# Reworked start-up of the first two projection units: product order, operand preparation, slot numbering, split first loads and spread cache copies

A Trainium2 kernel in Tile, reviewed for correctness before it was run.

## The reference

~~~python
import jax, jax.numpy as jnp
from jax import lax
import numpy as np
D_MODEL = 2048
BATCH = 1
SEQ = 1024
DEPTH = 1
DEC_BATCH = 8
DEC_SEQ = 8
PAST_LEN = 8192
PAGE_SIZE = 128
D_CONV = D_MODEL // 2
CONV_W = 3
HEAD_DIM = 64
D_ATTN = D_MODEL // 2
N_HEADS = D_ATTN // HEAD_DIM
N_KV_HEADS = N_HEADS // 4
GROUP = N_HEADS // N_KV_HEADS
D_KV = N_KV_HEADS * HEAD_DIM
WINDOW = 128
BLOCK = WINDOW
LN_EPS = 1e-5
ALPHA = (2 * DEPTH) ** 0.25
BETA = (8 * DEPTH) ** -0.25
NEG = -1e30
SPLIT_SIZES = (D_CONV, D_CONV, D_CONV, D_CONV, D_ATTN, D_KV, D_KV, D_ATTN, D_MODEL, D_MODEL)
D_IN_TOTAL = sum(SPLIT_SIZES)
SPLIT_OFFSETS = tuple(int(o) for o in np.cumsum(SPLIT_SIZES)[:-1])
kernel_name = "hybrid_shortconv_swa_sink_alibi_deepnorm_step"
def layer_norm(x, g, b):
    xf = x.astype(jnp.float32)
    mu = jnp.mean(xf, axis=-1, keepdims=True)
    var = jnp.mean(jnp.square(xf - mu), axis=-1, keepdims=True)
    y = (xf - mu) * lax.rsqrt(var + LN_EPS) * g.astype(jnp.float32) + b.astype(jnp.float32)
    return y.astype(x.dtype)
def alibi_slopes():
    h = jnp.arange(1, N_HEADS + 1, dtype=jnp.float32)
    return (2.0 ** (-8.0 * h / N_HEADS)).reshape(N_KV_HEADS, GROUP)
def short_conv(u, prev, conv_w):
    L = u.shape[1]
    u_pad = jnp.concatenate([prev.astype(u.dtype), u], axis=1)
    y = conv_w[0] * u_pad[:, 0:L]
    for tap in range(1, CONV_W):
        y = y + conv_w[tap] * u_pad[:, tap:tap + L]
    return y, u_pad[:, -(CONV_W - 1):]
def sink_window_attend(q, k, v, delta, valid, sinks):
    s = jnp.einsum('...qkgd,...skd->...kgqs', q.astype(jnp.float32), k.astype(jnp.float32)) * (HEAD_DIM ** -0.5)
    s = s - alibi_slopes()[:, :, None, None] * delta
    s = jnp.where(valid, s, NEG)
    sink = sinks.astype(jnp.float32).reshape(N_KV_HEADS, GROUP)[:, :, None, None]
    m = jnp.maximum(jnp.max(s, axis=-1, keepdims=True), sink)
    p = jnp.exp(s - m)
    denom = jnp.sum(p, axis=-1, keepdims=True) + jnp.exp(sink - m)
    o = jnp.einsum('...kgqs,...skd->...qkgd', p / denom, v.astype(jnp.float32))
    return o.astype(q.dtype)
def prompt_window_attention(q, k, v, sinks):
    b, L = q.shape[0], q.shape[1]
    nb = L // BLOCK
    qb = q.reshape(b, nb, BLOCK, N_KV_HEADS, GROUP, HEAD_DIM)
    kb = k.reshape(b, nb, BLOCK, N_KV_HEADS, HEAD_DIM)
    vb = v.reshape(b, nb, BLOCK, N_KV_HEADS, HEAD_DIM)
    def band(t):
        prev = jnp.concatenate([jnp.zeros_like(t[:, :1]), t[:, :-1]], axis=1)
        return jnp.concatenate([prev, t], axis=2)
    i = jnp.arange(BLOCK)[:, None]
    j = jnp.arange(2 * BLOCK)[None, :]
    delta = BLOCK + i - j
    blk = jnp.arange(nb)[:, None, None]
    valid = (delta >= 0) & (delta <= WINDOW) & ((blk > 0) | (j >= BLOCK))
    o = sink_window_attend(qb, band(kb), band(vb), delta.astype(jnp.float32),
                           valid[:, None, None], sinks)
    return o.reshape(b, L, D_ATTN), k[:, -WINDOW:], v[:, -WINDOW:]
def sample_window_attention(q, k, v, sinks, cache_k, cache_v):
    b, lq = q.shape[0], q.shape[1]
    k_all = jnp.concatenate([cache_k.astype(k.dtype), k], axis=1)
    v_all = jnp.concatenate([cache_v.astype(v.dtype), v], axis=1)
    i = jnp.arange(lq)[:, None]
    j = jnp.arange(WINDOW + lq)[None, :]
    delta = WINDOW + i - j
    valid = (delta >= 0) & (delta <= WINDOW)
    o = sink_window_attend(q, k_all, v_all, delta.astype(jnp.float32), valid, sinks)
    return o.reshape(b, lq, D_ATTN), k_all[:, -WINDOW:], v_all[:, -WINDOW:]
def hybrid_layer(x, conv_prev, attend_fn, w_in, conv_w, w_conv_out, w_attn_out, w_out, ln_g, ln_b):
    bsz, L, _ = x.shape
    proj = jnp.einsum('bld,de->ble', x, w_in)
    gb, gc, h, z_c, q, k, v, z_a, gate_c, gate_a = jnp.split(proj, SPLIT_OFFSETS, axis=-1)
    conv_out, conv_state = short_conv(gc * h, conv_prev, conv_w)
    y_c = jax.nn.silu(z_c) * gb * conv_out
    q = q.reshape(bsz, L, N_KV_HEADS, GROUP, HEAD_DIM)
    k = k.reshape(bsz, L, N_KV_HEADS, HEAD_DIM)
    v = v.reshape(bsz, L, N_KV_HEADS, HEAD_DIM)
    o, k_state, v_state = attend_fn(q, k, v)
    y_a = jax.nn.silu(z_a) * o
    merged = (jax.nn.sigmoid(gate_c) * jnp.einsum('blc,cd->bld', y_c, w_conv_out)
              + jax.nn.sigmoid(gate_a) * jnp.einsum('bla,ad->bld', y_a, w_attn_out))
    out = jnp.einsum('bld,de->ble', merged, w_out)
    y = layer_norm(ALPHA * x + out, ln_g, ln_b)
    return y, k_state, v_state, conv_state
def setup_inputs(seed: int = 0) -> dict:
    key = jax.random.key(seed)
    ks = jax.random.split(key, 16)
    f32 = jnp.float32
    col_scale = jnp.asarray(np.concatenate([
        np.full(D_CONV, 1.0), np.full(D_CONV, 1.0), np.full(D_CONV, BETA), np.full(D_CONV, 1.0),
        np.full(D_ATTN, 1.0), np.full(D_KV, 1.0), np.full(D_KV, BETA), np.full(D_ATTN, 1.0),
        np.full(D_MODEL, 1.0), np.full(D_MODEL, 1.0)]).astype(np.float32))
    x_prompt = jax.random.normal(ks[0], (BATCH, SEQ, D_MODEL), f32)
    x_sample = jax.random.normal(ks[1], (DEC_BATCH, DEC_SEQ, D_MODEL), f32)
    cache_k = jax.random.normal(ks[2], (DEPTH, DEC_BATCH, WINDOW, N_KV_HEADS, HEAD_DIM), f32)
    cache_v = jax.random.normal(ks[3], (DEPTH, DEC_BATCH, WINDOW, N_KV_HEADS, HEAD_DIM), f32) * BETA
    state_conv = jax.random.normal(ks[4], (DEPTH, DEC_BATCH, CONV_W - 1, D_CONV), f32) * BETA
    w_in = jax.random.normal(ks[5], (DEPTH, D_MODEL, D_IN_TOTAL), f32) * (D_MODEL ** -0.5) * col_scale
    conv_w = jax.random.normal(ks[6], (DEPTH, CONV_W, D_CONV), f32) * (CONV_W ** -0.5)
    attn_sinks = jax.random.normal(ks[7], (DEPTH, N_HEADS), f32) * 0.5
    w_conv_out = jax.random.normal(ks[8], (DEPTH, D_CONV, D_MODEL), f32) * (D_CONV ** -0.5) * BETA
    w_attn_out = jax.random.normal(ks[9], (DEPTH, D_ATTN, D_MODEL), f32) * (D_ATTN ** -0.5) * BETA
    w_out = jax.random.normal(ks[10], (DEPTH, D_MODEL, D_MODEL), f32) * (D_MODEL ** -0.5) * BETA
    ln_g = 1.0 + 0.02 * jax.random.normal(ks[11], (DEPTH, D_MODEL), f32)
    ln_b = 0.02 * jax.random.normal(ks[12], (DEPTH, D_MODEL), f32)
    return {"x_prompt": x_prompt, "x_sample": x_sample, "cache_k": cache_k, "cache_v": cache_v,
            "state_conv": state_conv, "w_in": w_in, "conv_w": conv_w, "attn_sinks": attn_sinks,
            "w_conv_out": w_conv_out, "w_attn_out": w_attn_out, "w_out": w_out,
            "ln_g": ln_g, "ln_b": ln_b}
def reference(x_prompt, x_sample, cache_k, cache_v, state_conv, w_in, conv_w, attn_sinks,
              w_conv_out, w_attn_out, w_out, ln_g, ln_b):
    xp, xs = x_prompt, x_sample
    kp_l, vp_l, cp_l, ks_l, vs_l, cs_l = [], [], [], [], [], []
    for l in range(DEPTH):
        sinks = attn_sinks[l]
        conv_zero = jnp.zeros((xp.shape[0], CONV_W - 1, D_CONV), xp.dtype)
        xp, kp, vp, cp = hybrid_layer(
            xp, conv_zero,
            lambda q, k, v, s_=sinks: prompt_window_attention(q, k, v, s_),
            w_in[l], conv_w[l], w_conv_out[l], w_attn_out[l], w_out[l], ln_g[l], ln_b[l])
        ck, cv = cache_k[l], cache_v[l]
        xs, k_s, v_s, c_s = hybrid_layer(
            xs, state_conv[l],
            lambda q, k, v, s_=sinks, ck_=ck, cv_=cv: sample_window_attention(q, k, v, s_, ck_, cv_),
            w_in[l], conv_w[l], w_conv_out[l], w_attn_out[l], w_out[l], ln_g[l], ln_b[l])
        kp_l.append(kp); vp_l.append(vp); cp_l.append(cp)
        ks_l.append(k_s); vs_l.append(v_s); cs_l.append(c_s)
    k_prompt = jnp.stack(kp_l)
    v_prompt = jnp.stack(vp_l)
    conv_prompt = jnp.stack(cp_l)
    k_sample = jnp.stack(ks_l)
    v_sample = jnp.stack(vs_l)
    conv_sample = jnp.stack(cs_l)
    return (xp, xs, k_prompt, v_prompt, conv_prompt, k_sample, v_sample, conv_sample)
_drawn_inputs = setup_inputs
def setup_inputs(seed=0):
    import zlib
    import numpy as np
    out = dict(_drawn_inputs(seed))
    spreads = {}
    factors = {'state_conv': 2.753,
     'attn_sinks': 46.628,
     'w_attn_out': 3.226,
     'ln_g': 8.428,
     'ln_b': 8.437}
    for name, (base, spread) in spreads.items():
        noise = np.random.default_rng([zlib.crc32(name.encode()), seed]).standard_normal(out[name].shape)
        drawn = base * np.exp(spread * noise) if base else spread * noise
        out[name] = __import__('jax').numpy.asarray(drawn.astype(out[name].dtype))
    for name, factor in factors.items():
        out[name] = (out[name] * factor).astype(out[name].dtype)
    return out
~~~

## The kernel before

This version passed the check below.

Parts that the change does not touch are left out, as marked.

~~~python
from contextlib import ExitStack
import numpy as np
import concourse.bass as bass
import concourse.tile as tile
from concourse import mybir
from concourse._compat import with_exitstack
F32 = mybir.dt.float32
F32R = mybir.dt.float32r
AF = mybir.ActivationFunctionType
ALU = mybir.AluOpType
AX = mybir.AxisListType
PSUM = bass.MemoryType.PSUM
DRAM = bass.MemoryType.DRAM
P = 128
D = 2048
KT = D // P
NS, ST = 8, 8
TS = NS * ST
SEQ = 1024
T = TS + SEQ
HALF = T // 2
CH = HALF // 2
NB = SEQ // P
WIN = 128
HD = 64
GB0, GC0, H0, ZC0, Q0, K0, V0, ZA0, GTC0, GTA0 = 0, 8, 16, 24, 32, 40, 42, 44, 52, 68
PAIRS = (
# ... lines 28 to 32 left out
KV, QZ, GT, CV = 0, 2, 10, 26
GROUPS = ((0, 576), (576, 512))
ALPHA = 2.0 ** 0.25
LN_EPS = 1e-5
QSCALE = HD ** -0.5
NX = 28
SLOTS = 36
WARM = 2
STEP = 14
SLOPES = [float(np.float32(2.0 ** (-8.0 * h / 16))) for h in range(1, 17)]
@with_exitstack
def tile_hybrid_step(
    ctx: ExitStack,
    tc: tile.TileContext,
    xt, x_p, x_s, win, wc, wa, wo, conv_w, state, ckt, ck, cv, sinks, ln_g, ln_b,
    ident_d, delta_d, sbias_d,
    y_p, y_s, k_p, v_p, conv_p, k_s, v_s, conv_s,
):
    nc = tc.nc
    def pool(name, bufs=1, space=None, stack=None, side=None):
        kw = {} if space is None else {"space": space}
        if side is not None:
            kw["side"] = side
        if space is not DRAM:
            kw["reuse_waits"] = "tile"
        return (stack or ctx).enter_context(tc.tile_pool(name=name, bufs=bufs, **kw))
# ... lines 59 to 61 left out
    def dram(name, shape, dt=F32):
        return dpool.tile(shape, dt, name=name, tag=name)
    pd = [dram(f"pd{i}", [P, 2, T]) for i in range(len(PAIRS))]
    yd = [dram(f"yd{k}", [P, T]) for k in range(KT)]
    sgd = [dram(f"sgd{d}", [P, 2, T]) for d in range(KT)]
# ... lines 67 to 72 left out
    class InOrder:
        def __init__(self, engine):
            self.engine, self.last = engine, None
        def __getattr__(self, name):
            f = getattr(self.engine, name)
            def issue(*args, **kw):
# ... lines 79 to 81 left out
                for ins in traced[n:]:
                    if ins.engine != first.ins.engine:
                        continue
                    if self.last is not None:
                        tc.add_manual_dep(
# ... lines 87 to 90 left out
                    self.last = ins
                return first
            return issue
    te, ve, se, dq = (InOrder(e) for e in (nc.tensor, nc.vector, nc.scalar, nc.sync))
    agenda = {}
    line = []
    clock = [0]
    pieces = [1]
    def at(step, what):
        assert step > clock[0]
        agenda.setdefault(step, []).append(what)
    def after(groups, what):
        at(clock[0] + groups, what)
    def tick():
        clock[0] += 1
        for what in agenda.pop(clock[0], ()):
            what()
        for _ in range(pieces[0]):
            if line:
                line.pop(0)()
    PS = {}
    banks_st = ExitStack()
    turn_of_sum = [0]
    def sums(name):
        r = turn_of_sum[0]
        turn_of_sum[0] += 1
        return [
            PS["ps"].tile([P, 2, 512], F32, name=f"{name}{s}", tag=f"sum{(r + i) % 3}", bufs=1)
            for i, s in enumerate("acb")
        ]
    def aux(name):
        return PS["ps"].tile([P, 512], F32, name=name, tag="ax", bufs=2)
    eps = cpool.tile([P, 1], F32, name="eps")
    ve.memset(eps, LN_EPS)
    ring = [pool("ring"), None]
    turn_of = [0]
    units = ExitStack()
    upool = pool("units", stack=units)
    def slot(shape, dt, name):
        i = turn_of[0] % (NX if ring[1] is None else SLOTS)
        turn_of[0] += 1
        full = ring[i >= NX].tile([P, T], dt, name=name, tag=f"slot{i}")
        return full[:, : shape[0] * shape[1]].rearrange("p (a b) -> p a b", a=shape[0])
    class Operands:
        def __init__(self, stage, name, sources):
            self.stage, self.name, self.sources = stage, name, sources
            self.x = [[None] * 4 for _ in range(7)]
            self.placed = [0] * 7
            self.leaves = None
            self.kept = None
        def load(self, r, c, tag):
            out = []
            for k, src in enumerate(self.sources):
                t = self.stage.tile([P, HALF], F32, name=f"x{tag}{self.name}{k}{r}{c}", tag=f"x{tag}{k}")
                dq.dma_start(t, src[r][:, c * HALF : (c + 1) * HALF])
                out.append(t)
            return out
        def load_all(self, between):
            self.b11 = self.load(0, 0, "a")
            between()
            self.b21 = self.load(1, 0, "d")
            between()
            self.t2 = self.load(1, 1, "c")
            self.t3 = self.load(0, 1, "b")
        def combine(self, k):
            line.append(lambda: ve.tensor_sub(self.t3[k], self.t2[k], self.t3[k]))
            line.append(lambda: ve.tensor_add(self.t2[k], self.t3[k], self.b11[k]))
        def spill(self, tiles, name):
            for k in range(4):
                dq.dma_start(self.kept[name][k], tiles[k])
        def fetch(self, name, tag):
            out = []
            for k in range(4):
                t = self.stage.tile([P, HALF], F32, name=f"x{tag}{self.name}{k}{name}", tag=f"x{tag}{k}")
                dq.dma_start(t, self.kept[name][k])
                out.append(t)
            return out
        def begin(self, gap, wait):
            self.kept = {n: [dram(f"x{n}{self.name}{k}", [P, HALF]) for k in range(4)] for n in ("t1", "p4")}
            parts = {}
            def part(r, c, tag):
                parts[tag] = self.load(r, c, tag)
            for i, what in enumerate(((0, 1, "b"), (1, 1, "c"), (0, 0, "a"), (1, 0, "d"))):
                after(1 + gap * i, lambda what=what: part(*what))
            def one(op, out, x, y, k):
                op(parts[out][k], parts[x][k], parts[y][k])
            def rows():
                self.spill(parts["d"], "p4")
                self.t3, self.t2 = parts["b"], parts["a"]
                self.b11 = self.load(0, 0, "c")
                self.b21 = self.load(1, 0, "d")
            todo = []
            for op, out, x, y in (
                (ve.tensor_sub, "b", "c", "b"), (ve.tensor_add, "a", "b", "a"),
                (ve.tensor_sub, "c", "c", "a"), (ve.tensor_sub, "d", "d", "a"),
            ):
                todo += [lambda a=(op, out, x, y, k): one(*a) for k in range(4)]
                if out == "c":
                    todo.append(lambda: self.spill(parts["c"], "t1"))
            for n, what in enumerate(todo + [rows]):
                after(wait + 2 * n, what)
        def put(self, i, before=None):
            pair = [None] * 4
            src = lambda k: (
                lambda: self.b11, lambda: self.b21, lambda: self.t2, lambda: self.t3,
                lambda: self.t1 if self.kept else self.t3, lambda: self.p4 if self.kept else self.b21,
                lambda: self.b22,
            )[i]()[k]
            def high(k):
                o = pair[k] = slot([2, HALF], F32R, f"x{self.name}{i}_{k}")
                se.copy(o[:, 0], src(k))
            def low(k):
                o = pair[k]
                ve.tensor_sub(o[:, 1], src(k), o[:, 0].bitcast(F32))
                self.x[i][k] = o
                self.placed[i] += 1
            def piece(k):
                if not self.kept:
                    if k < 4:
                        high(k)
                    if k:
                        low(k - 1)
                    return
                for n in {0: (0, 1), 1: (2,), 2: (3,)}.get(k, ()):
                    high(n)
                if k:
                    low(k - 1)
            def t1(k):
                ve.tensor_sub(self.t3[k], self.b22[k], self.t2[k])
            def p4(k):
                ve.tensor_sub(self.b21[k], self.b21[k], self.t2[k])
            def again():
                if self.kept and i == 0:
                    self.t1 = self.fetch("t1", "c")
                if self.kept and i == 1:
                    self.p4 = self.fetch("p4", "d")
                if i == 2:
                    self.b22 = self.load(1, 1, "a")
            for k in range(5):
                if k < 4 and before:
                    before(k)
                if k < 4 and i in (4, 5) and not self.kept:
                    line.append(lambda k=k: (t1, p4)[i - 4](k))
                line.append(lambda k=k: piece(k))
            line.append(again)
        def need(self, i):
            while self.placed[i] < 4:
                line.pop(0)()
    class Unit:
        ACC = (0, 1, 0, 2, 0, 2, 0)
        FRESH = (True, True, False, True, False, False, False)
        TAKE = (
            (0, 0, 0, True), (0, 0, 1, False), (1, 0, 0, True), (1, 1, 2, True),
            (1, 1, 0, False), (1, 0, 2, False), (0, 1, 0, True),
        )
        def __init__(self, name, src, ops, add=None, begin=None, taken=None, end=None):
            self.name, self.src, self.ops, self.add = name, src, ops, add
            self.begin, self.taken, self.end = begin, taken, end
            self.raw = self.c = self.accs = self.s = None
            self.w = {}
            self.loads_next = 0
        def load(self):
            self.raw = upool.tile([P, 4, 512], F32, name=f"wr{self.name}", tag="wr", bufs=2)
            dq.dma_start(self.raw.rearrange("p a b -> p (a b)"), self.src)
        def room(self):
            self.c = upool.tile([P, 2, T], F32, name=f"c{self.name}", tag="c", bufs=2)
            if self.add is not None:
                dq.dma_start(self.c, self.add)
        def sums(self, i):
            a11, a21, a12, a22 = (self.raw[:, q] for q in range(4))
            if i == 2:
                if self.s is None:
                    self.s = upool.tile([P, 2, 512], F32, name=f"ws{self.name}", tag="ws", bufs=1)
                ve.tensor_add(self.s[:, 0], a21, a22)
                ve.tensor_sub(self.s[:, 1], self.s[:, 0], a11)
            if i == 3:
                ve.tensor_sub(a21, a11, a21)
            if i == 6:
                ve.tensor_sub(a12, a12, self.s[:, 1])
        def high(self, i):
            a11, a21, a12, a22 = (self.raw[:, q] for q in range(4))
            w = wpool.tile([P, 2, 512], F32R, name=f"w{self.name}_{i}", tag="w", bufs=5)
            src = (a11, a12, self.s and self.s[:, 1], a21, self.s and self.s[:, 0], a22, a12)[i]
            se.copy(w[:, 0], src)
            self.w[i] = (w, src)
        def low(self, i):
            w, src = self.w[i]
            ve.tensor_sub(w[:, 1], src, w[:, 0].bitcast(F32))
        def products(self, i, k):
            w, xo = self.w[i][0], self.ops.x[i][k]
            acc = self.accs[self.ACC[i]]
            ks = slice(k * P, (k + 1) * P)
            first, last = self.FRESH[i] and k == 0, k == 3
            for wi, xi in ((0, 0), (0, 1), (1, 0)):
                for h in range(2):
                    te.matmul(
                        acc[:, h, :CH], w[:, wi, ks], xo[:, xi, h * CH : (h + 1) * CH],
                        start=first and wi == 0 and xi == 0, stop=last and wi == 1,
                        skip_group_check=not self.FRESH[i],
                    )
        def take(self, i):
            f, h, a, fresh = self.TAKE[i]
            dst = self.c[:, f, h * HALF : (h + 1) * HALF].rearrange("p (a b) -> p a b", a=2)
            val = self.accs[a][:, :, :CH]
            if fresh and self.add is None:
                se.copy(dst, val)
            else:
                ve.tensor_add(dst, dst, val)
            if self.taken:
                self.taken(self, i)
    def run(stream, ahead):
        order = list(dict.fromkeys(u for u, _ in stream))
        after_unit = dict(zip(order, order[1:] + [None]))
        made, summed = [0], [0]
        pending = [None]
        def settle():
            if pending[0]:
                u, i = pending[0]
                pending[0] = None
                u.take(i)
                if i == 6 and u.end:
                    u.end(u.c)
        def make_sums(upto):
            while summed[0] < min(upto, len(stream)):
                u, i = stream[summed[0]]
                u.sums(i)
                summed[0] += 1
        def make_high(upto, limit):
            todo = []
            while made[0] < min(upto, len(stream)) and len(todo) < limit:
                u, i = stream[made[0]]
                make_sums(made[0] + 1)
                u.high(i)
                todo.append((u, i))
                made[0] += 1
            return todo
        for g, (u, i) in enumerate(stream):
            if i == 0:
                if u.begin:
                    settle()
                    u.begin()
                if u.raw is None:
                    u.load()
                if u.c is None:
                    u.room()
                if u.accs is None:
                    u.accs = sums(f"ps{u.name}")
            u.ops.need(i)
            todo = make_high(g + 1, 9)
            for v, n in todo:
                v.low(n)
            nxt = after_unit[u]
            for k in range(4):
# ... lines 344 to 346 left out
                if k == 1:
                    todo = make_high(g + 1 + ahead(g), 2)
                if k == 2 and nxt and i == u.loads_next and nxt.raw is None:
                    nxt.load()
                if k == 2 and nxt and i == 4 and nxt.c is None:
                    nxt.room()
                if k == 3:
                    for v, n in todo:
                        v.low(n)
                    if g >= 14:
                        make_sums(g + 2 + ahead(g))
                tick()
            pending[0] = (u, i)
            if u.ops.leaves and u.ops.leaves[0] is u:
                u.ops.leaves[1].put(i)
        settle()
    stage_st = ExitStack()
    stage = pool("stage", stack=stage_st, side="right")
    x0 = Operands(stage, "a", [(xt[k], xt[k + 8]) for k in range(4)])
    first = ExitStack()
    ps0 = pool("ps0", space=PSUM, stack=first)
    fpool = pool("first", stack=first, side="right")
    acc = [ps0.tile([P, 2, 512], F32, name=f"first{i}", tag=f"first{i}") for i in range(4)]
    idle = fpool.tile([P, 2, 512], F32, name="idle", tag="idle")
    ve.memset(idle, 0.0)
    for i in range(WARM):
        te.matmul(acc[0][:, 0], idle[:, 0, 0:P], idle[:, 0], start=True, stop=True)
    both = [
        Unit(f"a{p}", win[p, 0], x0, end=lambda c, p=p: dq.dma_start(pd[p], c)) for p in range(2)
    ]
    rest = iter(both)
    x0.load_all(lambda: next(rest).load())
    for p, u in enumerate(both):
        u.accs = (acc[2 * p], acc[2 * p + 1], acc[2 * p + 1])
    both[1].loads_next = 5
    both[1].s = fpool.tile([P, 2, 512], F32, name="wsa1", tag="idle")
    x0.put(0)
    x0.put(1)
    def others():
        x0.put(2, x0.combine)
        for i in range(3, 7):
            x0.put(i)
    at(10, others)
    stream = [(u, i) for u in both for i in range(2)] + [(u, i) for i in range(2, 7) for u in both]
    pieces[0] = 2
    def one_by_one():
        first.close()
        PS["ps"] = pool("ps", space=PSUM, stack=banks_st)
        pieces[0] = 1
    def ahead(g):
        return min(g + 1, 3, 13 - g) if g < 13 else 3
    x1 = Operands(stage, "b", [(xt[k], xt[k + 8]) for k in range(4, 8)])
    def copies():
        for old, dst in ((ck, k_s), (cv, v_s)):
            dq.dma_start(dst[:, : WIN - ST, :], old[:, ST:, :])
    todo = []
    for p in range(2, len(PAIRS)):
        todo.append(Unit(
            f"a{p}", win[p, 0], x0,
            begin={2: one_by_one, 4: copies, 37: lambda: x1.begin(8, 50)}.get(p),
            end=lambda c, p=p: dq.dma_start(pd[p], c),
        ))
    x0.leaves = (todo[-1], x1)
    keep = ExitStack()
    late = {}
    pools = {}
    def open_keep():
        kpool = pools["keep"] = pool("keep", stack=keep)
        for name, shape in (
            ("ident", [P, P]), ("delta", [P, 2 * P]), ("sink", [P, 16]), ("nsink", [P, 16]),
            ("ssink", [32, 4]), ("nssink", [32, 4]), ("cw", [P, 8, 3]), ("stt", [P, 8, 16]),
            ("qkvs", [P, 12, TS]), ("szs", [P, 8, TS]), ("klast", [P, 2, P]), ("vlast", [P, 2, P]),
            ("ulast", [P, 8, 18]),
        ):
            late[name] = kpool.tile(shape, F32, name=name)
# ... lines 422 to 426 left out
        ] + [(late["cw"], conv_w), (late["stt"], state)]
        for n, (dst, src) in enumerate(loads):
            after(7 + 2 * n, lambda dst=dst, src=src: dq.dma_start(dst, src))
        def negate():
            ve.tensor_scalar(late["nsink"], late["sink"], -1.0, None, op0=ALU.mult)
            ve.tensor_scalar(late["nssink"], late["ssink"], -1.0, None, op0=ALU.mult)
        after(30, negate)
    def keys_values(i, c):
        sp = pools["heads"]
        qkvs, klast, vlast, ident = (late[n] for n in ("qkvs", "klast", "vlast", "ident"))
        def keys(e):
            t = sp.tile([P, SEQ], F32R, name=f"ks{i}_{e}", tag="ha")
            src = c[64 * e : 64 * e + 64, 0, TS:]
            se.copy(t[0:64], src)
            def low(h):
                s = slice(h * 512, h * 512 + 512)
                ve.tensor_sub(t[64:128, s], src[:, s], t[0:64, s].bitcast(F32))
            after(2, lambda: low(0))
            after(3, lambda: low(1))
            after(4, lambda: dq.dma_start(ksd[2 * i + e], t.bitcast(F32)))
        stage = sp.tile([P, SEQ], F32, name=f"vst{i}", tag="hb")
        def rest():
            se.copy(stage, c[:, 1, TS:])
            se.copy(qkvs[:, 8 + i, :], c[:, 0, 0:TS])
            se.copy(klast[:, i, :], c[:, 0, T - P :])
            se.copy(qkvs[:, 10 + i, :], c[:, 1, 0:TS])
        def blocks(b0):
            t = aux(f"pv{i}_{b0}")
            for b in range(4):
                te.transpose(
                    t[:, b * P : (b + 1) * P], stage[:, (b0 + b) * P : (b0 + b + 1) * P], ident
                )
            vc = sp.tile([P, 2, 4, P], F32R, name=f"vc{i}_{b0}", tag="hc")
            tv = t.rearrange("p (b e d) -> p e b d", b=4, e=2)
            def high():
                for e in range(2):
                    se.copy(vc[:, e, :, 0:64], tv[:, e])
                if b0:
                    se.copy(vlast[:, i, :], t[:, 3 * P :])
            def low():
                for e in range(2):
                    ve.tensor_sub(vc[:, e, :, 64:128], tv[:, e], vc[:, e, :, 0:64].bitcast(F32))
                    dq.dma_start(vcd[2 * i + e][:, b0 : b0 + 4, :], vc[:, e].bitcast(F32))
            after(1, high)
            after(3, low)
        after(1, lambda: keys(0))
        after(4, rest)
        after(6, lambda: keys(1))
        after(9, lambda: blocks(0))
        after(14, lambda: blocks(4))
    def queries(j, c):
        sp = pools["heads"]
        q = [sp.tile([P, SEQ], F32R, name=f"q{h}{j}", tag=f"h{h}") for h in "ab"]
        sz = sp.tile([P, T], F32, name=f"sz{j}", tag="hc")
        src = c[:, 0, TS:]
        def high():
            se.mul(q[0], src, QSCALE)
            se.mul(late["qkvs"][:, j, :], c[:, 0, 0:TS], QSCALE)
        def low(h):
            s = slice(h * 512, h * 512 + 512)
            ve.scalar_tensor_tensor(
                q[1][:, s], src[:, s], QSCALE, q[0][:, s].bitcast(F32), op0=ALU.mult, op1=ALU.subtract
            )
        def store(hl):
# ... lines 491 to 495 left out
        def silu(h):
            s = slice(h * HALF, (h + 1) * HALF)
            ve.tensor_mul(sz[:, s], sz[:, s], c[:, 1, s])
        def out():
            ve.tensor_copy(late["szs"][:, j, :], sz[:, 0:TS])
            dq.dma_start(szd[j], sz[:, TS:])
        after(1, high)
        after(3, lambda: store(0))
        after(3, lambda: low(0))
        after(4, lambda: low(1))
        after(5, lambda: store(1))
        after(4, lambda: se.activation(sz, c[:, 1], AF.Sigmoid))
# ... lines 508 to 510 left out
    class Step:
        def __init__(self, j, blk, t):
# ... lines 513 to 517 left out
            self.n = f"{j}_{blk}"
            for dt, what in (
                (0, self.load), (14, self.scores), (16, self.biased), (18, self.maximum),
                (20, self.exponents), (23, self.sums), (22, self.load_values), (24, self.normed),
                (27, self.turn), (29, self.high), (31, self.low), (35, self.output),
                (37, self.half), (39, self.joined), (40, self.gated),
            ):
                at(t + dt, what)
        def load(self):
            j, n, ap = self.j, self.n, pools["attn"]
            self.q = ap.tile([P, 2, 2, P], F32R, name=f"qt{n}", tag="qt", bufs=2)
            for f in range(2):
                dq.dma_start(self.q[64 * f : 64 * f + 64].bitcast(F32), qd[j][self.blk])
            self.ks = ap.tile([P, 256], F32R, name=f"kt{n}", tag="kt", bufs=2)
            dq.dma_start(self.ks[:, : self.nk].bitcast(F32), ksd[self.g][:, self.lo : self.lo + self.nk])
        def load_values(self):
            blk, n, nb, ap = self.blk, self.n, self.nb, pools["attn"]
            self.vc = ap.tile([P, 2, P], F32R, name=f"vt{n}", tag="vt", bufs=2)
            dq.dma_start(self.vc[:, 2 - nb :].bitcast(F32), vcd[self.g][:, blk + 1 - nb : blk + 1])
            self.sz = ap.tile([P, P], F32, name=f"szt{n}", tag="szt", bufs=2)
# ... lines 538 to 545 left out
        def biased(self):
            nk = self.nk
            self.p = pools["attn"].tile([P, 2, 256], F32, name=f"p{self.n}", tag="p", bufs=2)
# ... lines 549 to 553 left out
        def small(self, tag):
            return pools["attn"].tile([P, 2], F32, name=f"{tag}{self.n}", tag=tag, bufs=2)
        def maximum(self):
# ... lines 557 to 559 left out
            ve.scalar_tensor_tensor(
                nm, nm, -1.0, late["nsink"][:, 2 * j : 2 * j + 2], op0=ALU.mult, op1=ALU.min
            )
            self.es = es = self.small("es")
            ve.tensor_add(es, nm, late["sink"][:, 2 * j : 2 * j + 2])
        def exponents(self):
# ... lines 566 to 572 left out
            se.activation(self.es, self.es, AF.Exp)
        def sums(self):
            ve.tensor_add(self.den, self.den, self.es)
            ve.reciprocal(self.den, self.den)
# ... lines 577 to 586 left out
        def high(self):
            self.pp = pools["attn"].tile([P, 2, 2, 256], F32R, name=f"pp{self.n}", tag="pp")
            se.copy(self.pp[:, 0, : self.nb], self.t)
        def low(self):
            ve.tensor_sub(self.pp[:, 1, : self.nb], self.t, self.pp[:, 0, : self.nb].bitcast(F32))
        def output(self):
            nb = self.nb
            self.po = po = aux(f"po{self.n}")
            for c in range(nb):
                v = self.vc[:, 2 - nb + c, :]
                te.matmul(po[:, :256], v, self.pp[:, 0, c], start=c == 0, stop=False)
                te.matmul(po[:, :256], v, self.pp[:, 1, c], start=False, stop=c == nb - 1)
        def half(self):
            self.ot = pools["attn"].tile([P, 256], F32, name=f"ot{self.n}", tag="ot")
            se.copy(self.ot[0:64, :], self.po[64:128, :256])
        def joined(self):
            self.o = pools["attn"].tile([P, P], F32, name=f"o{self.n}", tag="o", bufs=2)
# ... lines 604 to 624 left out
    def open_samples():
        sp = pools["sample"] = pool("sample", stack=sam)
        kn = late["kn"] = sp.tile([TS, 2, P], F32, name="kn")
        vn = late["vn"] = sp.tile([TS, 2, P], F32, name="vn")
        tn = late["tn"] = sp.tile([32, 160], F32, name="tn")
        ve.memset(tn, 0.0)
        kl = sp.tile([P, 2, P], F32, name="kl")
# ... lines 632 to 642 left out
        def store():
            dq.dma_start(k_p, kl.rearrange("p a b -> p (a b)"))
            dq.dma_start(v_p, vlast.rearrange("p a b -> p (a b)"))
        def store_new(src, dst, b):
            dq.dma_start(
                dst[b, WIN - ST :, :],
                src[b * ST : (b + 1) * ST].rearrange("p a b -> p (a b)"),
            )
        after(2, lambda: turned(0))
        after(6, lambda: turned(1))
        after(10, store)
        for i, (src, dst) in enumerate(((kn, k_s), (vn, v_s))):
            for b in range(NS):
                after(12 + 5 * (8 * i + b), lambda src=src, dst=dst, b=b: store_new(src, dst, b))
    NH = NS // 2
    def sample(g, hb):
        sp, qkvs, szs, tn, vn = pools["sample"], late["qkvs"], late["szs"], late["tn"], late["vn"]
        own = tn.rearrange("p (b l) -> p b l", b=NH)[:, :, 0:ST]
        L = WIN + ST
        n = f"{g}_{hb}"
# ... lines 663 to 665 left out
        sbias = sp.tile([32, L], F32, name=f"sbias{n}", tag="sbias", bufs=2)
        dq.dma_start(sbias, sbias_d[:, g])
        kt = sp.tile([HD, NH, L], F32, name=f"skt{n}", tag="skt", bufs=2)
        dq.dma_start(kt[:, :, 0:WIN], ckt[g][:, bs])
        va = sp.tile([P, NH, HD], F32, name=f"sva{n}", tag="sva", bufs=2)
        dq.dma_start(va, cv.rearrange("b w c -> w b c")[:, bs, g * HD : (g + 1) * HD])
        qs = sp.tile([HD, NH, 4, ST], F32, name=f"sqs{n}", tag="sqs")
        t = sp.tile([32, NH, L], F32, name=f"st{n}", tag="st")
        pa = sp.tile([P, P], F32, name=f"spa{n}", tag="spa")
        pn = sp.tile([TS, P], F32, name=f"spn{n}", tag="spn")
        nm = sp.tile([32, NH], F32, name=f"snm{n}", tag="snm")
        es = sp.tile([32, NH], F32, name=f"ses{n}", tag="ses")
        den = sp.tile([32, NH], F32, name=f"sden{n}", tag="sden")
        o = sp.tile([P, 2, NH, ST], F32, name=f"so{n}", tag="so")
        box = {}
        def rows():
            ve.tensor_copy(
                kt[:, :, WIN:], qkvs[half, 8 + g // 2, new].rearrange("p (b t) -> p b t", b=NH)
            )
            for h in range(4):
# ... lines 686 to 690 left out
        def scores(b0):
            pv = aux(f"sps{n}_{b0}")[0:32, 0 : 2 * L].rearrange("p (b l) -> p b l", b=2)
            for b in range(2):
                te.matmul(
                    pv[:, b, :], qs[:, b0 + b].rearrange("p h t -> p (h t)"), kt[:, b0 + b, :],
                    start=True, stop=True,
                )
            def biased():
# ... lines 699 to 701 left out
        def maximum():
            ve.tensor_reduce(nm, t, axis=AX.X, op=ALU.max)
            ve.tensor_scalar(nm, nm, -1.0, late["nssink"][:, g : g + 1], op0=ALU.mult, op1=ALU.min)
        def exponents():
            se.activation(es, nm, AF.Exp, bias=late["ssink"][:, g : g + 1])
# ... lines 707 to 713 left out
        def normed(b0):
            for b in (b0, b0 + 1):
                d = den[:, b : b + 1]
                ve.tensor_scalar(t[:, b, 0:WIN], t[:, b, 0:WIN], d, None, op0=ALU.mult)
                ve.tensor_scalar(own[:, b, :], t[:, b, WIN:], d, None, op0=ALU.mult)
        def turn(i):
            k = slice(32 * i, 32 * i + 32)
# ... lines 721 to 724 left out
        def output():
            po = box["po"] = aux(f"spo{n}")
            te.matmul(po[0:64, 0:P], vn[new, g // 2, half], pn[new], start=True, stop=False)
            for b in range(NH):
                c = slice(b * 32, (b + 1) * 32)
                te.matmul(po[0:64, c], va[:, b, :], pa[:, c], start=False, stop=b == NH - 1)
        def heads():
            pov = box["po"][0:64, 0:P].rearrange("p (b h t) -> p b h t", b=NH, h=4)
# ... lines 733 to 735 left out
        def gated():
            for jj in range(2):
# ... lines 738 to 740 left out
                if hb:
                    dq.dma_start(yd[8 + j][:, 0:TS], szs[:, j, :])
        for dt, what in (
            (10, rows), (13, lambda: scores(0)), (27, lambda: scores(2)), (30, maximum), (32, exponents),
            (36, sums_), (37, lambda: normed(0)), (38, lambda: normed(2)),
            (39, lambda: turn(0)), (40, lambda: turn(1)), (41, lambda: turn(2)), (42, lambda: turn(3)),
            (43, turn_new), (55, output), (57, heads), (59, gated),
        ):
            after(dt, what)
    con = ExitStack()
    box_y = {}
    def convolved(ct, c):
        cp, cw, stt, ulast = pools["conv"], late["cw"], late["stt"], late["ulast"]
        u = cp.tile([P, 80 + 2 + SEQ], F32, name=f"u{ct}", tag="u")
        us = u[:, 0:80].rearrange("p (b t) -> p b t", b=NS)
        w = 80 + SEQ
        y = cp.tile([P, w], F32, name=f"cv{ct}", tag="cv")
        box_y[ct] = y
        def head():
            ve.tensor_copy(us[:, :, 0:2], stt[:, ct, :].rearrange("p (b t) -> p b t", b=NS))
            ve.memset(u[:, 80:82], 0.0)
            ve.tensor_mul(
                us[:, :, 2:10],
                c[:, 0, 0:TS].rearrange("p (b t) -> p b t", b=NS),
                c[:, 1, 0:TS].rearrange("p (b t) -> p b t", b=NS),
            )
        def body(h):
            s = slice(h * 512, (h + 1) * 512)
            ve.tensor_mul(u[:, 82:][:, s], c[:, 0, TS:][:, s], c[:, 1, TS:][:, s])
        def tail():
            ve.tensor_copy(
                ulast[:, ct, 0:16].rearrange("p (b t) -> p b t", b=NS), us[:, :, 8:10]
            )
            ve.tensor_copy(ulast[:, ct, 16:18], u[:, 80 + SEQ :])
        def tap(i, h):
            s0, s1 = (0, w // 2) if h == 0 else (w // 2, w)
            ve.scalar_tensor_tensor(
                y[:, s0:s1], u[:, s0 + i : s1 + i], cw[:, ct, i : i + 1], y[:, s0:s1], op0=ALU.mult, op1=ALU.add
            )
        for dt, what in (
            (1, head), (2, lambda: body(0)), (3, lambda: body(1)), (4, tail),
            (5, lambda: se.mul(y, u[:, 0:w], cw[:, ct, 0:1])),
            (8, lambda: tap(1, 0)), (9, lambda: tap(1, 1)), (10, lambda: tap(2, 0)), (11, lambda: tap(2, 1)),
        ):
            after(dt, what)
    def mixed(ct, c):
        cp, y = pools["conv"], box_y.pop(ct)
        s_ = cp.tile([P, T], F32, name=f"s{ct}", tag="s")
        ys = y[:, 0:80].rearrange("p (b t) -> p b t", b=NS)[:, :, 0:8]
        g = c[:, 0]
        def small():
            gs = g[:, 0:TS].rearrange("p (b t) -> p b t", b=NS)
            ve.tensor_mul(gs, gs, ys)
        def conv_part(h):
            s = slice(h * 512, (h + 1) * 512)
            ve.tensor_mul(g[:, TS:][:, s], g[:, TS:][:, s], y[:, 80:][:, s])
        def silu(h):
            s = slice(h * HALF, (h + 1) * HALF)
            ve.tensor_mul(s_[:, s], s_[:, s], c[:, 1, s])
        def both_(h):
            s = slice(h * HALF, (h + 1) * HALF)
            ve.tensor_mul(g[:, s], g[:, s], s_[:, s])
        for dt, what in (
            (1, lambda: se.activation(s_, c[:, 1], AF.Sigmoid)), (1, small),
            (2, lambda: conv_part(0)), (3, lambda: conv_part(1)),
            (5, lambda: silu(0)), (6, lambda: silu(1)), (7, lambda: both_(0)), (8, lambda: both_(1)),
            (9, lambda: dq.dma_start(yd[ct], g)),
        ):
            after(dt, what)
    def conv_state(h):
        pts = late["pts"]
# ... lines 812 to 819 left out
        after(2, out)
    def project(p, end, begin=None):
        u = Unit(f"b{p}", win[p, 1], x1, add=pd[p], begin=begin, end=end)
        todo.append(u)
        return u
# ... lines 825 to 847 left out
    def open_conv():
        sam.close()
        pools["conv"] = cp = pool("conv", stack=con)
        late["pts"] = cp.tile([18, 8, P], F32, name="cst")
# ... lines 852 to 877 left out
    def gated(b, i, nxt):
        pos = {1: (0, 0), 4: (1, 1), 5: (1, 0), 6: (0, 1)}
        tiles = {}
        def fetch(q):
            f, h = pos[q]
            hs = slice(h * HALF, (h + 1) * HALF)
            t = tiles[q] = [pools["merge"].tile([P, HALF], F32, name=f"sg{b}_{i}_{q}", tag="sg", bufs=3)]
            dq.dma_start(t[0], sgd[i + 8 * f][:, b, hs])
            if b:
                t.append(pools["merge"].tile([P, HALF], F32, name=f"cmo{i}_{q}", tag="cmo", bufs=3))
# ... lines 888 to 930 left out
    po, mq = pool("po", space=PSUM), pools["oraw"]
    def split(hi, lo, raw):
        nc.scalar.copy(hi, raw)
        nc.vector.tensor_sub(lo, raw, hi.bitcast(F32))
    matmul = te.matmul
    ORDER = [k for i in range(8) for k in (i, i + 8)]
    def weight(k, n):
        raw = mq.tile([P, 512], F32, name="wraw", tag="wraw", bufs=4)
        nc.sync.dma_start(raw, wo[k * P : (k + 1) * P, n * 512 : (n + 1) * 512])
        w = wpool.tile([P, 2, 512], F32R, name="wo", tag="w", bufs=5)
# ... lines 941 to 948 left out
    def operand(gi, k):
        t0, tn = GROUPS[gi]
        raw = mq.tile([P, tn], F32, name=f"yr{gi}_{k}", tag="yr", bufs=3)
# ... lines 952 to 959 left out
    gB = op.tile([P, D], F32, name="gB")
    bB = op.tile([P, D], F32, name="bB")
# ... lines 962 to 966 left out
    class Out:
        def __init__(self, gi, i, m):
# ... lines 969 to 975 left out
            self.stats = op.tile([P, len(self.sizes), 6], F32, name=f"st{self.n}", tag=f"stats{len(self.sizes)}", bufs=6)
        def load(self, n):
            if n % 2 == 0:
                pair = slot([2, 512], F32, f"r{self.n}_{n}")
# ... lines 980 to 982 left out
            )
        def matmuls(self, acc, k, hi, lo, first, last):
            if self.packed:
                s = ms[k // 8][:, k % 8]
# ... lines 987 to 993 left out
        def residual(self, n, acc, c=slice(0, 512), i=None):
# ... lines 995 to 997 left out
            if self.packed:
                t = op.tile([TS, 512], F32, name=f"pk{n}", tag="pk")
# ... lines 1000 to 1002 left out
        def moments(self):
            bn = self.rows
            small = lambda tag, w=1: op.tile([P, w], F32, name=f"{tag}{self.n}", tag=tag, bufs=2)[:bn]
# ... lines 1006 to 1025 left out
    BANKS = (6, 7, 4, 5, 0, 1, 2, 3)
    def banks(name, n):
        out = []
        for i in range(n):
            b = BANKS[turn[0] % 8]
            out.append(po.tile([P, 512], F32, name=f"{name}_{i}", tag=f"bank{b}", bufs=1))
            turn[0] += 1
        return out
    for b in range(8):
        po.tile([P, 512], F32, name=f"o{b}", tag=f"bank{b}", bufs=1)
# ... lines 1036 to 1075 left out
    for k in ORDER:
        raw = mq.tile([P, 512], F32, name="wraw", tag="wraw", bufs=4)
# ... lines 1078 to 1080 left out
        else:
            w = wpool.tile([P, 2, 512], F32R, name=f"l{k}", tag="w", bufs=5)
# ... lines 1083 to 1110 left out
def kernel(x_prompt, x_sample, cache_k, cache_v, state_conv, w_in, conv_w, attn_sinks,
# ... lines 1112 to 1145 left out
    for name, v in lay.items():
        v = np.ascontiguousarray(v)
        arrays[f"in_{name}"] = v
        args.append(nc.dram_tensor(f"in_{name}", v.shape, F32, kind="ExternalInput").ap())
    for name, shape in outs:
        args.append(nc.dram_tensor(f"out_{name}", shape, F32, kind="ExternalOutput").ap())
# ... lines 1152 to 1166 left out
~~~

## The change

The first two units should begin multiplying sooner, without waiting for all of x and both complete weight tiles. A `FirstUnit` class runs the seven Strassen–Winograd products in the order 0, 1, 6, 3, 2, 4, 5, so plain quarters are used first and combined operands later. Weights and x arrive in pieces in that same order, and b22 is consumed before it is overwritten, which saves a second load. Operand slots get fixed numbers so that later operand sets still line up, and the cache copies are spread over time as one DMA per batch row.

~~~diff
--- before.py
+++ after.py
@@ -125,37 +125,36 @@
     ring = [pool("ring"), None]
     turn_of = [0]
     units = ExitStack()
     upool = pool("units", stack=units)
-    def slot(shape, dt, name):
-        i = turn_of[0] % (NX if ring[1] is None else SLOTS)
-        turn_of[0] += 1
+    def slot(shape, dt, name, i=None):
+        if i is None:
+            i = turn_of[0] % SLOTS
+            turn_of[0] += 1
         full = ring[i >= NX].tile([P, T], dt, name=name, tag=f"slot{i}")
         return full[:, : shape[0] * shape[1]].rearrange("p (a b) -> p a b", a=shape[0])
     class Operands:
         def __init__(self, stage, name, sources):
             self.stage, self.name, self.sources = stage, name, sources
             self.x = [[None] * 4 for _ in range(7)]
             self.placed = [0] * 7
             self.leaves = None
-            self.kept = None
+            self.kept = self.b22 = None
         def load(self, r, c, tag):
             out = []
             for k, src in enumerate(self.sources):
                 t = self.stage.tile([P, HALF], F32, name=f"x{tag}{self.name}{k}{r}{c}", tag=f"x{tag}{k}")
                 dq.dma_start(t, src[r][:, c * HALF : (c + 1) * HALF])
                 out.append(t)
             return out
-        def load_all(self, between):
-            self.b11 = self.load(0, 0, "a")
-            between()
-            self.b21 = self.load(1, 0, "d")
-            between()
-            self.t2 = self.load(1, 1, "c")
-            self.t3 = self.load(0, 1, "b")
-        def combine(self, k):
-            line.append(lambda: ve.tensor_sub(self.t3[k], self.t2[k], self.t3[k]))
-            line.append(lambda: ve.tensor_add(self.t2[k], self.t3[k], self.b11[k]))
+        def load_one(self, r, c, tag, k):
+            t = self.stage.tile([P, HALF], F32, name=f"x{tag}{self.name}{k}{r}{c}", tag=f"x{tag}{k}")
+            dq.dma_start(t, self.sources[k][r][:, c * HALF : (c + 1) * HALF])
+            return t
+        def third(self, k):
+            line.append(lambda: ve.tensor_sub(self.t2[k], self.t2[k], self.t3[k]))
+        def second(self, k):
+            line.append(lambda: ve.tensor_add(self.t2[k], self.t2[k], self.b11[k]))
         def spill(self, tiles, name):
             for k in range(4):
                 dq.dma_start(self.kept[name][k], tiles[k])
         def fetch(self, name, tag):
@@ -191,14 +190,14 @@
                 after(wait + 2 * n, what)
         def put(self, i, before=None):
             pair = [None] * 4
             src = lambda k: (
-                lambda: self.b11, lambda: self.b21, lambda: self.t2, lambda: self.t3,
+                lambda: self.b11, lambda: self.b21, lambda: self.t2, lambda: self.t3 if self.kept else self.t2,
                 lambda: self.t1 if self.kept else self.t3, lambda: self.p4 if self.kept else self.b21,
-                lambda: self.b22,
+                lambda: self.b22 or self.t2,
             )[i]()[k]
             def high(k):
-                o = pair[k] = slot([2, HALF], F32R, f"x{self.name}{i}_{k}")
+                o = pair[k] = slot([2, HALF], F32R, f"x{self.name}{i}_{k}", 4 * i + k)
                 se.copy(o[:, 0], src(k))
             def low(k):
                 o = pair[k]
                 ve.tensor_sub(o[:, 1], src(k), o[:, 0].bitcast(F32))
@@ -215,17 +214,17 @@
                     high(n)
                 if k:
                     low(k - 1)
             def t1(k):
-                ve.tensor_sub(self.t3[k], self.b22[k], self.t2[k])
+                ve.tensor_sub(self.t3[k], self.t3[k], self.b11[k])
             def p4(k):
                 ve.tensor_sub(self.b21[k], self.b21[k], self.t2[k])
             def again():
                 if self.kept and i == 0:
                     self.t1 = self.fetch("t1", "c")
                 if self.kept and i == 1:
                     self.p4 = self.fetch("p4", "d")
-                if i == 2:
+                if self.kept and i == 2:
                     self.b22 = self.load(1, 1, "a")
             for k in range(5):
                 if k < 4 and before:
                     before(k)
@@ -236,8 +235,9 @@
         def need(self, i):
             while self.placed[i] < 4:
                 line.pop(0)()
     class Unit:
+        FINAL = 6
         ACC = (0, 1, 0, 2, 0, 2, 0)
         FRESH = (True, True, False, True, False, False, False)
         TAKE = (
             (0, 0, 0, True), (0, 0, 1, False), (1, 0, 0, True), (1, 1, 2, True),
@@ -248,11 +248,15 @@
             self.begin, self.taken, self.end = begin, taken, end
             self.raw = self.c = self.accs = self.s = None
             self.w = {}
             self.loads_next = 0
-        def load(self):
-            self.raw = upool.tile([P, 4, 512], F32, name=f"wr{self.name}", tag="wr", bufs=2)
-            dq.dma_start(self.raw.rearrange("p a b -> p (a b)"), self.src)
+        def load(self, q=None):
+            if self.raw is None:
+                self.raw = upool.tile([P, 4, 512], F32, name=f"wr{self.name}", tag="wr", bufs=2)
+            if q is None:
+                dq.dma_start(self.raw.rearrange("p a b -> p (a b)"), self.src)
+            else:
+                dq.dma_start(self.raw[:, q], self.src[:, q * 512 : (q + 1) * 512])
         def room(self):
             self.c = upool.tile([P, 2, T], F32, name=f"c{self.name}", tag="c", bufs=2)
             if self.add is not None:
                 dq.dma_start(self.c, self.add)
@@ -267,16 +271,20 @@
                 ve.tensor_sub(a21, a11, a21)
             if i == 6:
                 ve.tensor_sub(a12, a12, self.s[:, 1])
         def high(self, i):
+            if i in self.w:
+                return
             a11, a21, a12, a22 = (self.raw[:, q] for q in range(4))
             w = wpool.tile([P, 2, 512], F32R, name=f"w{self.name}_{i}", tag="w", bufs=5)
             src = (a11, a12, self.s and self.s[:, 1], a21, self.s and self.s[:, 0], a22, a12)[i]
             se.copy(w[:, 0], src)
             self.w[i] = (w, src)
         def low(self, i):
             w, src = self.w[i]
-            ve.tensor_sub(w[:, 1], src, w[:, 0].bitcast(F32))
+            if src is not None:
+                ve.tensor_sub(w[:, 1], src, w[:, 0].bitcast(F32))
+            self.w[i] = (w, None)
         def products(self, i, k):
             w, xo = self.w[i][0], self.ops.x[i][k]
             acc = self.accs[self.ACC[i]]
             ks = slice(k * P, (k + 1) * P)
@@ -297,8 +305,25 @@
             else:
                 ve.tensor_add(dst, dst, val)
             if self.taken:
                 self.taken(self, i)
+    class FirstUnit(Unit):
+        ACC = (0, 1, 0, 1, 0, 1, 1)
+        FRESH = (True, True, False, True, False, False, True)
+        TAKES = (
+            [(0, 0, 0, True)], [(0, 0, 1, False)], [(1, 0, 0, True)], [(1, 1, 1, True)],
+            [(1, 1, 0, False), (0, 1, 0, False)], [(1, 0, 1, False)], [(0, 1, 1, True)],
+        )
+        FINAL = 5
+        def sums(self, i):
+            if i == 6:
+                super().sums(2)
+            if i != 2:
+                super().sums(i)
+        def take(self, i):
+            for t in self.TAKES[i]:
+                self.TAKE = {i: t}
+                super().take(i)
     def run(stream, ahead):
         order = list(dict.fromkeys(u for u, _ in stream))
         after_unit = dict(zip(order, order[1:] + [None]))
         made, summed = [0], [0]
@@ -307,9 +332,9 @@
             if pending[0]:
                 u, i = pending[0]
                 pending[0] = None
                 u.take(i)
-                if i == 6 and u.end:
+                if i == u.FINAL and u.end:
                     u.end(u.c)
         def make_sums(upto):
             while summed[0] < min(upto, len(stream)):
                 u, i = stream[summed[0]]
@@ -367,39 +392,56 @@
     ps0 = pool("ps0", space=PSUM, stack=first)
     fpool = pool("first", stack=first, side="right")
     acc = [ps0.tile([P, 2, 512], F32, name=f"first{i}", tag=f"first{i}") for i in range(4)]
     idle = fpool.tile([P, 2, 512], F32, name="idle", tag="idle")
-    ve.memset(idle, 0.0)
+    ve.memset(idle[:, 0], 0.0)
     for i in range(WARM):
         te.matmul(acc[0][:, 0], idle[:, 0, 0:P], idle[:, 0], start=True, stop=True)
     both = [
-        Unit(f"a{p}", win[p, 0], x0, end=lambda c, p=p: dq.dma_start(pd[p], c)) for p in range(2)
+        FirstUnit(f"a{p}", win[p, 0], x0, end=lambda c, p=p: dq.dma_start(pd[p], c)) for p in range(2)
     ]
-    rest = iter(both)
-    x0.load_all(lambda: next(rest).load())
     for p, u in enumerate(both):
-        u.accs = (acc[2 * p], acc[2 * p + 1], acc[2 * p + 1])
-    both[1].loads_next = 5
+        u.accs = acc[2 * p : 2 * p + 2]
+    x0.b11 = [x0.load_one(0, 0, "a", 0)]
+    both[0].load(0)
+    x0.b11 += [x0.load_one(0, 0, "a", k) for k in range(1, 4)]
+    both[1].load(0)
+    both[0].load(2)
+    x0.b21 = x0.load(1, 0, "d")
+    both[1].load(2)
+    both[0].load(1)
+    both[0].load(3)
+    x0.t2 = x0.load(1, 1, "c")
+    both[1].load(1)
+    both[1].load(3)
+    x0.t3 = x0.load(0, 1, "b")
+    both[1].loads_next = 4
     both[1].s = fpool.tile([P, 2, 512], F32, name="wsa1", tag="idle")
     x0.put(0)
-    x0.put(1)
+    line.insert(1, lambda: both[0].high(0))
+    line.insert(3, lambda: both[0].low(0))
     def others():
-        x0.put(2, x0.combine)
-        for i in range(3, 7):
-            x0.put(i)
-    at(10, others)
-    stream = [(u, i) for u in both for i in range(2)] + [(u, i) for i in range(2, 7) for u in both]
+        x0.put(3, x0.third)
+        x0.put(2, x0.second)
+        x0.put(4)
+        x0.put(5)
+    at(4, lambda: x0.put(1))
+    at(12, lambda: x0.put(6))
+    at(18, others)
+    stream = [(u, i) for i in (0, 1, 6, 3, 2, 4, 5) for u in both]
     pieces[0] = 2
     def one_by_one():
         first.close()
         PS["ps"] = pool("ps", space=PSUM, stack=banks_st)
         pieces[0] = 1
     def ahead(g):
-        return min(g + 1, 3, 13 - g) if g < 13 else 3
+        return 1 if g < 5 else min(3, 13 - g) if g < 13 else 3
     x1 = Operands(stage, "b", [(xt[k], xt[k + 8]) for k in range(4, 8)])
     def copies():
-        for old, dst in ((ck, k_s), (cv, v_s)):
-            dq.dma_start(dst[:, : WIN - ST, :], old[:, ST:, :])
+        for i, (old, dst) in enumerate(((ck, k_s), (cv, v_s))):
+            for b in range(NS):
+                after(1 + 28 * i + 56 * b, lambda old=old, dst=dst, b=b: dq.dma_start(
+                    dst[b, : WIN - ST, :], old[b, ST:, :]))
     todo = []
     for p in range(2, len(PAIRS)):
         todo.append(Unit(
             f"a{p}", win[p, 0], x0,
~~~

## The check

The check is the build for the chip, then a run in the instruction-level simulator with its race detector on. The run must end, and the outputs must be finite and agree with the reference within bounds. The ways it can end:

A. it passes
B. a data race: two accesses to the same memory (SBUF, PSUM or DRAM) that nothing orders, a PSUM bank conflict among them
C. a semaphore race: a wait that different increments can meet, or an increment or clear that is not ordered with a wait and can change what the wait sees
D. deadlock or hang: instructions wait on each other for ever, whether the build finds the cycle, the simulator stops, or the run times out
E. NaN or inf turns up in an output or on the way
F. wrong values: finite, but they differ from the reference by more than the check allows
G. a read of memory that was never written or still holds another tile's data, or an access out of bounds
H. the build refuses the kernel: no space, an operand or instruction that the hardware rules do not allow, or a check of the builder such as low-precision accumulation
I. the chip stops the program with an error

## The review, before the run

**Algebra of the new order.** `ACC = (0, 1, 0, 1, 0, 1, 1)` uses two accumulators.
- Products 0 and 1 give C00 = P1 + P2.
- Product 6 starts acc1 fresh and is copied to C01.
- Product 3 starts acc1 fresh again and is copied to C11.
- Product 2 adds to acc0, giving U2, copied to C10.
- Product 4 gives U2 + P5, added to both C11 and C01.
- Product 5 adds −P4 to P7 in acc1, added to C10.

All four quarters are complete after product 5, which matches `FINAL = 5`.

**In-place x tiles.** `line` is first in, first out.
- `put(6)` (step 12) reads raw b22 from `t2`, and its last piece runs at tick 14.
- `third` (from step 18) makes `t2` = b22−b12, and `second` then makes b22−b12+b11.
- `t1` turns `t3` into b12−b11 after `third` has read it.
- `p4` uses the finished `t2`.
- `b11` is never changed in place, and `again` now reloads tag "a" only when `kept` is set.

The `kept` operand sets still take their old branches, including `self.b22 or self.t2`.

**In-place weights, the least trusted place.** `sums(6)` overwrites a12, which product 1 also reads.
- For unit 0, `high(1)` is issued at g=1, k=1 and `low(1)` at g=1, k=3. `sums(6)` comes at g=3, k=1.
- For unit 1, `low(1)` is at g=2, k=3 and `sums(6)` at g=4, k=1. The shorter `ahead` (1 for g<5) keeps this order.
- a21 is overwritten by `sums(3)` at g=5, after S1 and S2 exist. a11 and a22 are never changed.

**Weight split.** Inserting at 1 and 3 gives piece0, high, piece1, low, all popped by `need(0)`. The later `make_high` and `low` calls do nothing, through `if i in self.w` and `src is not None`. The fifth-previous `w` tile has always been multiplied already: the sixth is made at g=4 and replaces the one used at g=0.

**PSUM.** Each half of an accumulator is one bank. The take of unit 0 is issued during unit 1's group, so it precedes unit 0's next fresh start on acc1. Fresh groups start at k=0 and stop at k=3. Products 2, 4 and 5 accumulate onto columns already written, with the group check skipped. Nothing else starts in those banks in between. `settle()` precedes `first.close()`.

**Slots.** `4 * i + k` covers 0 to 27, all in `ring[0]`, and matches what x1 used before. The automatic counter starts at 0, so it needs `ring[1]` only from its 29th call. The visible callers come after the units. Self-reuse is still 36 calls apart.

**Raw, c and s tiles.** The next unit's load is issued at g=11, k=2. Unit 0's last read of its raw tile (`high(5)`, `low(5)`) is at g=9, so the in-order DMA queue is not blocked by later work. c has two buffers; unit 0's store is issued at g=13 and the third unit's first write at g=15. `wsa1` replaces `idle` after the warm-up matmuls and is written in full before it is read.

**Uninitialised reads.** Only `idle[:, 0]` is cleared, and both warm-up operands lie inside it. All four raw quarters are loaded, and the `src` column slices match the layout of the single whole load.

**Cache copies.** The sixteen DMAs write rows 0 to 119 of each b; `store_new` writes 120 to 127. The last one is due 421 ticks after unit 4 begins, well inside the run. `at` always receives a later step.

**Numerics.** C01 now adds P3 in SBUF fp32 rather than in PSUM, which is a rounding-level change.

**Remaining doubt.** Some output-phase lines are not shown and could depend on the old slot offset or on `load_all`.

A 90%, B 1%, C 1%, D 3%, E 0.5%, F 2%, G 1%, H 1%, I 0.5%

Forecast: A

## The result

The version passed the check. It also gave the right result on a Trainium2 chip.

## Why

The version passed the check and gave the right result on a chip. No earlier try and no run with a part left out is shown, so what follows rests on the code. Every slip named below is not run.

**Operand tiles changed in place.** Product 6 needs raw b22, which now lives only in `t2`.
- `at(12, lambda: x0.put(6))` adds six items to `line`. With `pieces[0] = 2` they are popped at ticks 12 to 14.
- `at(18, others)` only then lets `third` overwrite `t2`. `line` is first in, first out, so the copies precede the overwrite in code order, and Tile orders the engines from there.
- `t1` forms b12−b11 in `t3` after `third` has read it. `p4` uses the finished `t2`.
- Had `put(6)` been queued behind the pieces of `others`, with both in `line` before `need(6)` at g=4, `self.b22 or self.t2` would have handed product 6 the combined operand: finite and wrong.

**Weight tile changed in place.** `sums(6)` overwrites a12, and product 1 also takes a12 as its weight.
- For the first unit, `high(1)` and `low(1)` are issued at g=1, and `sums(6)` at g=3. For the second unit they are at g=2 and g=4.
- The stream alternates the two units and the call at k=1 makes at most two entries. One such batch therefore cannot hold both product 1 and product 6 of the same unit.
- The present `ahead` makes one entry per group there. A limit of three together with a longer `ahead`, such as 3 at g=1, would put both in one batch. `low(1)` would then subtract from a changed a12, and the pair would no longer sum to a12.

**Accumulators.** acc1 holds P1, then P6, then P3+P5.
- `FRESH` is True for products 1, 6 and 3, so each restarts acc1 at k=0 in both banks. Product 5 adds onto P3.
- `pending` holds one entry, so a take must be issued before the end of the following group or it would be lost. That group belongs to the other unit, so the read precedes the next fresh start in code order.
- The takes give C00 = P0+P1, C10 = P0+P2+P3+P5, C11 = P3+P0+P2+P4 and C01 = P6+P0+P2+P4. These are the sums of the old `TAKE`.
- A False for product 6 in `FRESH` would have left P1 in C01. The Trainium skill's PSUM page says such a mistake raises no error and shows only in the numbers.

**Slot numbers.** `4 * i + k` ties a slot to its product, whatever the order of the puts.
- With the old counter and the new order, x0's product 6 would hold slots 8 to 11. Those are the slots x1's `put(2)` would take.
- In code order, that put follows product 2 of the last unit that uses x0, and the holder's last readers, the matmuls of product 6, come later still.
- By the visible counts, VectorE's `low` for that put would come before the take of product 4, and product 6 must wait for that take on acc0. The wait would close into a deadlock.

**Buffers and ranges.**
- The sixth `w` tile is made at g=4, after the matmuls of g=0 that read the tile it replaces.
- The third unit's raw load is issued at g=11, after the first unit's last raw read at g=9.
- Only `idle[:, 0]` is cleared, and the warm-up reads nothing else.
- The cache copies write rows 0 to 119 of each batch entry and `store_new` writes rows 120 to 127.

**Not settled.** The callers of the automatic `slot` counter in the output phase are partly left out. Only the pass shows that starting at 0 is harmless there. Whether the change is faster is not shown.

## On a chip

By the Trainium skill's PSUM page, a wrong restart of an accumulation group gives wrong numbers on the chip without an error, so there only a comparison with the reference can confirm the reuse of acc1. That comparison came out right on a Trainium2 chip for this version. Nothing shown gives the timing.

## The review in hindsight

The forecast of A was right. The deciding step was counting groups and ticks for two of the places where data is overwritten in place: `t2` between ticks 14 and 18, and a12 between `low(1)` and `sums(6)`. The algebra of `TAKES` was worked through quarter by quarter as well.

One step is true but gives a reason that was not needed: "The shorter `ahead` (1 for g<5) keeps this order." The old formula would also keep it. It gives `high(1)` and `low(1)` of both units at g=1 and `sums(6)` at g=2. With either formula, the limit of two in `make_high` together with the alternating stream is enough to keep product 1 and product 6 of one unit out of the same batch.

The slot paragraph checked that the new numbers match the old ones, but did not say why fixed numbers are needed. With the old counter, the new put order would have set x1's `put(2)` waiting for a product that comes later in code. The doubt left on the output phase was fair, since those lines are left out.

## What to carry to other kernels

When a change reorders products whose operands are overwritten in place, list for each tile the last raw read and the first overwrite, and place both on one count of groups or ticks. Check also that slots handed out by a counter still line up with the next set, because a new order can move them. When an accumulator is reused more often, check that each new sum restarts it and that its old value has been taken first, since on the chip a missed restart shows only in the numbers.
